# A change to a kernel

A Trainium2 kernel in raw Bass. Each change is traced through the code before it is run; then its result is given, and at the end why.

## The inputs

From the reference program:

~~~python
D_MODEL = 1024
BATCH = 1
SEQ = 256
DEPTH = 2
DEC_BATCH = 1
DEC_SEQ = 256
PAST_LEN = 128
N_EVEN = (DEPTH + 1) // 2
N_ODD = DEPTH // 2
ALPHA = (2.0 * DEPTH) ** 0.25
BETA = (8.0 * DEPTH) ** -0.25
LN_EPS = 1e-5
D_FF = 2816
CONV_W = 4
CONV_PAD_LEFT = 2
ML_WIDTH = D_MODEL
ML_HEADS = 4
ML_DH = ML_WIDTH // ML_HEADS
ML_QKV_BLOCK = 4
ML_NBLK = ML_WIDTH // ML_QKV_BLOCK
ML_CHUNK = 128
LRU_WIDTH = D_MODEL
LRU_BLOCKS = 16
LRU_BDIM = LRU_WIDTH // LRU_BLOCKS
LRU_C = 8.0
HG_HEADS = 8
HG_DH = 128
HG_WIDTH = HG_HEADS * HG_DH
HG_CHUNK = 16
RET_HEADS = 4
RET_DK = 256
RET_DV = 256
RET_QK_WIDTH = RET_HEADS * RET_DK
RET_WIDTH = RET_HEADS * RET_DV
RET_CHUNK = 128
ROPE_BASE = 10000.0
EVEN_SIZES = [ML_WIDTH, ML_WIDTH, LRU_WIDTH, LRU_WIDTH]
ODD_SIZES = [HG_WIDTH] * 5 + [RET_QK_WIDTH, RET_QK_WIDTH, RET_WIDTH, RET_WIDTH]
EVEN_IN = sum(EVEN_SIZES)
ODD_IN = sum(ODD_SIZES)
kernel_name = 'hybrid_bidir_mlstm_rglru_hgrn2_retnet_encoder'
~~~

The reference program's inputs, by name, type and shape:

~~~text
x_prompt: float32 [1, 256, 1024]
x_sample: float32 [1, 256, 1024]
ffn_a_w_in: float32 [2, 1024, 5632]
ffn_a_w_out: float32 [2, 2816, 1024]
ffn_b_w_in: float32 [2, 1024, 5632]
ffn_b_w_out: float32 [2, 2816, 1024]
ln_g: float32 [2, 3, 1024]
ln_b: float32 [2, 3, 1024]
ev_w_in: float32 [1, 1024, 4096]
ev_w_out: float32 [1, 2048, 1024]
ml_conv_w: float32 [1, 4, 1024]
ml_conv_b: float32 [1, 1024]
ml_wq: float32 [1, 256, 4, 4]
ml_wk: float32 [1, 256, 4, 4]
ml_wv: float32 [1, 256, 4, 4]
ml_w_ig: float32 [1, 2, 3072, 4]
ml_b_ig: float32 [1, 2, 4]
ml_w_fg: float32 [1, 2, 3072, 4]
ml_b_fg: float32 [1, 2, 4]
ml_norm_g: float32 [1, 1024]
lru_conv_w: float32 [1, 4, 1024]
lru_conv_b: float32 [1, 1024]
lru_w_a: float32 [1, 2, 16, 64, 64]
lru_b_a: float32 [1, 2, 1024]
lru_w_x: float32 [1, 2, 16, 64, 64]
lru_b_x: float32 [1, 2, 1024]
lru_lambda: float32 [1, 2, 1024]
od_w_in: float32 [1, 1024, 9216]
od_w_out: float32 [1, 2048, 1024]
hg_lb_logits: float32 [2, 1024]
hg_norm_g: float32 [1, 1024]
ret_norm_g: float32 [1, 1024]
~~~

## The kernel

This version passes the check below. Parts that the changes do not touch are left out, as marked.

~~~python
from contextlib import ExitStack
import concourse.bass as bass
import numpy as np
from concourse import mybir
F32 = mybir.dt.float32
F32R = mybir.dt.float32r
U8 = mybir.dt.uint8
ALU = mybir.AluOpType
ACT = mybir.ActivationFunctionType
P = 128
SEQS, L = 2, 256
T = SEQS * L
SB = L // P
NB = SEQS * SB
D = 1024
KD = D // P
FF = 2816
FT = FF // P
KH = FT // 2
DEPTH = 2
ALPHA = (2.0 * DEPTH) ** 0.25
EPS = 1e-5
IN_SLOTS, OUT_SLOTS = 2 * FT, 2 * KD
EV_SLOTS, OD_SLOTS = 4 * KD, 9 * KD
NH = 4
HT = 2
HG = 8
LEVELS = 7
PAD = 3
AHEAD = (1, 3, 5, 6)
VEC = {}
for _name, _n in (("ln_g", 6 * KD), ("ln_b", 6 * KD), ("ml_cw", 4 * KD), ("ml_cb", KD), ("ml_g", KD),
                  ("lru_cw", 4 * KD), ("lru_cb", KD), ("b_a", 2 * KD), ("b_x", 2 * KD), ("lam", 2 * KD),
                  ("lb", 2 * KD), ("hg_g", KD), ("ret_g", KD)):
    VEC[_name] = sum(n for _, n in VEC.values()), _n
NV = sum(n for _, n in VEC.values())
CON = {}
# ... lines 38 to 40 left out
NC = sum(n for _, n in CON.values())
NO = 2 * L + NH * 3 * P
def build(nc, a):
    off = [(nc.sbuf_base + 63) // 64 * 64]
    def at(name, shape, dt, where):
        return nc.alloc_sbuf_tensor_at(name, shape, dt, offset=where)
    def size(shape, dt):
        n = 1
        for s in shape[1:]:
            n *= s
        return (n * (1 if dt == U8 else 4) + 31) // 32 * 32
    def sb(name, shape, dt=F32, area=off):
        t = at("sb_" + name, shape, dt, area[0])
        area[0] += size(shape, dt)
        assert area[0] <= nc.sbuf_usable_end, (name, area[0], nc.sbuf_usable_end)
        return t
    x = sb("x", [P, KD, T])
    xh = sb("xh", [P, KD, T], F32R)
    xl = sb("xl", [P, KD, T], F32R)
# ... lines 60 to 64 left out
    pmask = sb("pmask", [P, LEVELS, P], U8)
    w4 = sb("w4", [P, 3, KD, 4])
    wg = sb("wg", [P, 3 * KD, 4, NH])
    gb = sb("gb", [NH, 4])
    sel = sb("sel", [NH, NH, P])
    sp = sb("sp", [P, 3, 2 * KD])
    hbias = sb("hbias", [P, 4 * KD])
    lb = sb("lb", [P, 3, KD])
    gT = sb("gT", [P, 2, NB, NH])
    odd_area = [off[0]]
    odc = sb("odc", [P, NO], F32, odd_area)
    ev_area = [off[0]]
    negM = sb("negM", [NH, 2, T], F32, ev_area)
    thr = sb("thr", [NH, 2, T], F32, ev_area)
    free = max(odd_area[0], ev_area[0])
    fa = [free]
    hh = sb("hh", [P, FT, T], F32R, fa)
    hl = sb("hl", [P, FT, T], F32R, fa)
    sg = sb("sg", [P, 2, T], F32, fa)
    hf = sb("hf", [P, 2, T], F32, fa)
    sq = at("sb_sq", [P, KD, T], F32, free)
    mask_f = at("sb_mask_f", [P, LEVELS, P], F32, fa[0] - LEVELS * P * 4)
    ma = [free]
    yhA = sb("yhA", [P, KD, T], F32R, ma)
    ylA = sb("ylA", [P, KD, T], F32R, ma)
    yB = ma[0]
    yhB = sb("yhB", [P, KD, T], F32R, ma)
# ... lines 92 to 133 left out
    TA = sb("TA", [P, 3, T], F32, ha)
    TB = sb("TB", [P, 3, T // 2], F32, ha)
    Lo = sb("Lo", [P, 2, T], F32, ha)
    Up = sb("Up", [P, 2, T], F32, ha)
    KQ = sb("KQ", [P, 2, 2, T], F32, hy)
# ... lines 139 to 155 left out
    rrec = sb("rrec", [P, T], F32, ra)
    def cn(name):
        o, n = CON[name]
        return con[:, o:o + n]
    def vc(name, i, n=1):
        return vec[:, bass.ds(VEC[name][0] + i, n)]
    ident, tri = cn("ident"), cn("tri")
    cos, sin = odc[:, 0:L], odc[:, L:2 * L]
    def seqs(ap):
        return ap.rearrange("p (s t) -> p s t", s=SEQS)
    def blocks(ap):
        return ap.rearrange("p (b t) -> p b t", b=NB)
    def halves(ap, B):
        v = ap.rearrange("p r (n two b) -> p r n two b", two=2, b=B)
        return v[:, :, :, 0, :], v[:, :, :, 1, :]
    def spread(ap, B):
        return ap[:, :, :, None].to_broadcast([P, 2, T // (2 * B), B])
    with ExitStack() as ctx:
        ps = ctx.enter_context(nc.psum_tensor("ps", [P, 8, T], F32))
        def sem(name):
            return ctx.enter_context(nc.semaphore("s_" + name))
        const_in, odd_in, x_in, out_done = sem("const_in"), sem("odd_in"), sem("x_in"), sem("out_done")
        raw_in, bd_in = [sem("raw_in0"), sem("raw_in1")], [sem("bd_in0"), sem("bd_in1")]
        hi_done, lo_done, w_used = sem("hi_done"), sem("lo_done"), sem("w_used")
        prep_d, prep_a = sem("prep_d"), sem("prep_a")
        step_done = sem("step_done")
        y_done, mean_mm, cen_done, sq_done = sem("y_done"), sem("mean_mm"), sem("cen_done"), sem("sq_done")
        var_mm, var_in, rstd_done = sem("var_mm"), sem("var_in"), sem("rstd_done")
        x_done, xh_done, xl_done = sem("x_done"), sem("xh_done"), sem("xl_done")
        silu_done, glu_done, h_done = sem("silu_done"), sem("glu_done"), sem("h_done")
        um_zero, u_ev, c_lin, c_done, bd_done = sem("um_zero"), sem("u_ev"), sem("c_lin"), sem("c_done"), sem("bd_done")
        q_mm, k_mm, v_mm, q_ev, k_ev, v_ev = (sem(n) for n in ("q_mm", "k_mm", "v_mm", "q_ev", "k_ev", "v_ev"))
        vt_mm, vt_ev, gates_mm, gtok_ev, rows_mm = (sem(n) for n in ("vt_mm", "vt_ev", "gates_mm", "gtok_ev", "rows_mm"))
        rows_a, g_done, marg_done, thr_done, gT_mm, gT_ev = (
            sem(n) for n in ("rows_a", "g_done", "marg_done", "thr_done", "gT_mm", "gT_ev"))
# ... lines 191 to 212 left out
        stages = []
        for kind in kinds:
            n0 = sum(own[k] + OUT_SLOTS for k, _, _ in stages)
            stages.append((kind, n0, sum(k == "ffn" for k, _, _ in stages)))
        MIX_EVEN, MIX_ODD = NH + KD, HG + NH
        class Slot:
            def __init__(self, n0, i, per, j):
                self.half, self.par = n0 // 2 + (per // 2) * i + j // 2, j % 2
                self.n = 2 * self.half + self.par
        block = ctx.enter_context(nc.Block())
        @block.sync
        def _(sync):
            def load(src, kt, sl):
                sync.wait_ge(hi_done, sl.n + 1)
                sync.wait_ge(lo_done, sl.n + 1)
                sync.dma_start(raw[:, sl.par, 0:kt * P], src).then_inc(raw_in[sl.par], 16)
            def stream(w, first, n, kt, n0):
                with sync.Fori(0, n // 2) as i:
                    for j in range(2):
                        load(slot_of(w, first + 2 * i + j), kt, Slot(n0, i, 2, j))
            def slot_of(w, n):
                return w[bass.ds(n, 1), :, :].rearrange("a p c -> (a p) c")
            sync.dma_start(x[:], a["x_in"].rearrange("k p t -> p k t")).then_inc(x_in, 16)
            for kind, n0, fi in stages:
                if kind == "ffn":
                    stream(a["w_in"], fi * IN_SLOTS, IN_SLOTS, KD, n0)
                    stream(a["w_out"], fi * OUT_SLOTS, OUT_SLOTS, KH, n0 + IN_SLOTS)
                elif kind == "even":
                    stream(a["w_ev"], 0, 2 * KD, KD, n0)
                    with sync.Fori(0, KD // 2) as i:
                        for j in range(2):
                            for h in range(2):
                                load(slot_of(a["w_ev"], 2 * KD + 4 * i + 2 * j + h), KD,
                                     Slot(n0 + 2 * KD, i, 4, 2 * j + h))
                            sync.wait_ge(lzero, 1)
                            sync.wait_ge(lg_mm, 8 * i + 1)
                            for b in range(2):
                                sync.dma_start(
                                    lbd[64 * b:64 * b + 64, j, :, 64 * b:64 * b + 64],
                                    a["w_lru"][bass.ds(4 * i + 2 * j + b, 1), :, :, :].rearrange(
                                        "a c g d -> (a c) g d")).then_inc(bd_in[j], 16)
                    stream(a["w_evo"], 0, OUT_SLOTS, KD, n0 + EV_SLOTS)
                else:
                    sync.wait_ge(mix_done, MIX_EVEN)
                    sync.dma_start(odc[:], a["odc"]).then_inc(odd_in, 16)
                    stream(a["w_od"], 0, OD_SLOTS, KD, n0)
                    stream(a["w_odo"], 0, OUT_SLOTS, KD, n0 + OD_SLOTS)
            sync.wait_ge(x_done, KD * len(stages))
            sync.dma_start(a["out"].rearrange("k p t -> p k t"), x[:]).then_inc(out_done, 16)
            sync.wait_ge(out_done, 16)
        @block.gpsimd
        def _(pool):
            pool.sem_inc(lo_done, 2)
            pool.sem_inc(lix_done, 1)
            for t, name in ((con, "con"), (vec, "vec"), (mask_f, "pmask"), (w4, "w4"), (wg, "wg"), (gb, "gb"), (sel, "sel")):
                pool.dma_start(t[:], a[name]).then_inc(const_in, 16)
            def lo(kt, sl):
                pool.wait_ge(hi_done, sl.n + 3)
                n = kt * P
                pool.tensor_tensor(wl[:, sl.par, 0:n], raw[:, sl.par, 0:n], wh[:, sl.par, 0:n].bitcast(F32),
                                   ALU.subtract).then_inc(lo_done, 1)
            def los(n, kt, n0):
                with pool.Fori(0, n // 2) as i:
                    for j in range(2):
                        lo(kt, Slot(n0, i, 2, j))
            for kind, n0, fi in stages:
                if kind == "ffn":
                    los(IN_SLOTS, KD, n0)
                    los(OUT_SLOTS, KH, n0 + IN_SLOTS)
                elif kind == "even":
                    los(2 * KD, KD, n0)
                    with pool.Fori(0, KD) as t:
                        for j in range(2):
                            lo(KD, Slot(n0 + 2 * KD, t, 2, j))
                        pool.wait_ge(lt_done, 4 * t + 5)
                        pool.wait_ge(mix_done, NH + t)
                        x_ = lx[:].rearrange("p s t -> p (s t)")[:, None, :].to_broadcast([P, 2, T])
                        pool.tensor_tensor(lix[:], th[:, 1, :, :], x_, ALU.mult).then_inc(lix_done, 1)
                        pool.wait_ge(lix_done, 2 * t + 2)
                        pool.tensor_tensor(lix[:], lix[:], x_, ALU.add).then_inc(lix_done, 1)
                    los(OUT_SLOTS, KD, n0 + EV_SLOTS)
                else:
                    los(OD_SLOTS, KD, n0)
                    los(OUT_SLOTS, KD, n0 + OD_SLOTS)
        @block.tensor
        def _(pe):
            pe.sem_inc(w_used, 2)
            for s in (lg_mm, rvt_mm, a_pv, a_diag_mm):
                pe.sem_inc(s, 1)
            def proj(bank, kt, sl, rh, rl, start=True, stop=True):
                pe.wait_ge(hi_done, sl.n + 3)
                pe.wait_ge(lo_done, sl.n + 3)
                out = ps[:, bank, :]
                for k in range(kt):
                    w_h, w_l = (w[:, sl.par, k * P:k * P + P] for w in (wh, wl))
                    pe.matmul(out, w_l, rh(k), start=start and k == 0, stop=False)
                    pe.matmul(out, w_h, rl(k), start=False, stop=False)
                    mm = pe.matmul(out, w_h, rh(k), start=False, stop=stop and k == kt - 1)
                mm.then_inc(w_used, 1)
            def of_x(bank, sl):
                proj(bank, KD, sl, lambda k: xh[:, k, :], lambda k: xl[:, k, :])
            def ffn_in(fi, n0):
                with pe.Fori(0, FT // 2) as i:
                    for b in range(2):
                        pe.wait_ge(glu_done, FT * fi + 2 * i + b + 1)
                        of_x(2 * b, Slot(n0, i, 4, 2 * b))
                        of_x(2 * b + 1, Slot(n0, i, 4, 2 * b + 1))
            def out_phase(ln, n0, kt, parts):
                pe.matmul(ps[:, 6, :], zeros, x0, start=True, stop=False, skip_group_check=True)
                with pe.Fori(0, KD // 2) as i:
                    for b in range(2):
                        pe.wait_ge(y_done, KD * ln + 2 * i + b + 1)
                        for kh, (rh, rl) in enumerate(parts):
                            proj(4 + b, kt, Slot(n0, i, 4, 2 * b + kh), rh, rl, start=kh == 0, stop=kh == 1)
                    for b in range(2):
                        pe.wait_ge(y_done, KD * ln + 2 * i + b + 3)
                        pe.matmul(ps[:, 6, :], cn("mean_d"),
                                  x[:, bass.ds(2 * i + b, 1), :].rearrange("p a t -> p (a t)"),
                                  start=False, stop=False, skip_group_check=True)
                pe.matmul(ps[:, 6, :], zeros, x0, start=False, stop=True, skip_group_check=True).then_inc(mean_mm, 1)
            zeros = cn("zeros")
            x0 = x[:, 0, :]
            def norm_var(ln):
                for k in range(KD):
                    pe.wait_ge(sq_done, KD * ln + k + 1)
                    mm = pe.matmul(ps[:, 7, :], cn("mean_d"), sq[:, k, :], start=k == 0, stop=k == KD - 1)
                mm.then_inc(var_mm, 1)
            def head_mean(c, bank, src, banked):
                pe.wait_ge(hv_done, c + 1)
                banked()
                for z in range(HT):
                    mm = pe.matmul(ps[:, bank, :], cn("mean_256"), src[:, z, :], start=z == 0, stop=z == HT - 1)
                mm.then_inc(hmean_mm, 1)
            def head_var(c, bank, src):
                pe.wait_ge(hsq_done, c + 1)
                for z in range(HT):
                    mm = pe.matmul(ps[:, bank, :], cn("mean_256"), src(z), start=z == 0, stop=z == HT - 1)
                mm.then_inc(hvar_mm, 1)
            def even(n0):
                for t in range(KD + 2):
# ... lines 353 to 374 left out
                    if 1 <= t <= KD:
# ... lines 376 to 378 left out
                        if m >= 1:
                            pe.wait_ge(q_ev, m)
                        pe.matmul(ps[:, 2, :], bd[:, 0, :], cc[:, m % 2, :], start=True, stop=True).then_inc(q_mm, 1)
                        if m >= 1:
                            pe.wait_ge(k_ev, m)
# ... lines 384 to 454 left out
                def lru(i, j):
                    t = 2 * i + j
                    pe.wait_ge(lu_ev, t + 1)
                    of_x(0, Slot(n1, i, 4, 2 * j))
                    pe.wait_ge(gelu_done, t + 1)
                    of_x(1, Slot(n1, i, 4, 2 * j + 1))
                    pe.wait_ge(lx_done, t + 1)
                    pe.wait_ge(bd_in[j], 32 * (i + 1))
                    for g in range(4):
                        pe.wait_ge(lt_done, 4 * t + 1)
                        pe.matmul(ps[:, 2 + g, :], lbd[:, j, g, :], lx[:].rearrange("p s t -> p (s t)"),
                                  start=True, stop=True).then_inc(lg_mm, 1)
# ... lines 467 to 473 left out
                def front(h):
                    pe.wait_ge(a_i, h + 1)
                    for b_ in range(NB):
                        mm = pe.transpose(ps[:, 3, b_ * P:(b_ + 1) * P], hi_[:, b_ * P:(b_ + 1) * P], ident)
                    mm.then_inc(a_vt_mm, 1)
                def diag(h):
                    pe.wait_ge(a_kq, h + 1)
                    pe.wait_ge(a_off, h + 1)
                    for b_ in range(NB):
                        c = slice(b_ * P, (b_ + 1) * P)
                        mm = pe.matmul(ps[:, 5, c], ks[:, c], hq[:, c], start=True, stop=True)
                    mm.then_inc(a_diag_mm, 1)
# ... lines 486 to 488 left out
                    def nxt(k):
                        pe.wait_ge(*read[k])
                        of_x(hgrn_in[k], Slot(n0, i, 10, 5 * b + 5 + k))
# ... lines 492 to 540 left out
                    def slot(m, bank):
                        of_x(bank, Slot(n1, r, 8, m))
# ... lines 543 to 577 left out
                def turn_v(r, z):
                    pe.wait_ge(rv_ev, HT * r + z + 1)
                    pe.wait_ge(rvt_ev, HT * r + z + 1)
                    for b_ in range(NB):
                        mm = pe.transpose(ps[:, 5, b_ * P:(b_ + 1) * P], rv[:, b_ * P:(b_ + 1) * P], ident)
                    mm.then_inc(rvt_mm, 1)
# ... lines 584 to 588 left out
            for st, (kind, n0, fi) in enumerate(stages):
                pe.wait_ge(xl_done, KD * (st + 1))
                if kind == "ffn":
                    ffn_in(fi, n0)
                    pe.wait_ge(h_done, FT * (fi + 1))
                    out_phase(st, n0 + IN_SLOTS, KH, [
                        (lambda k: hh[:, k, :], lambda k: hl[:, k, :]),
                        (lambda k: hh[:, KH + k, :], lambda k: hl[:, KH + k, :])])
                else:
                    (even if kind == "even" else odd)(n0)
                    mixed += MIX_EVEN if kind == "even" else MIX_ODD
                    pe.wait_ge(mix_done, mixed)
                    out_phase(st, n0 + own[kind], KD, [
                        (lambda k: yhA[:, k, :], lambda k: ylA[:, k, :]),
                        (lambda k: yhB[:, k, :], lambda k: ylB[:, k, :])])
                norm_var(st)
        @block.scalar
        def _(act):
            def split(kt, sl):
                act.wait_ge(raw_in[sl.par], 16 * (sl.half + 1))
                act.wait_ge(w_used, sl.n + 1)
                act.activation(wh[:, sl.par, 0:kt * P], raw[:, sl.par, 0:kt * P], ACT.Copy).then_inc(hi_done, 1)
            def used(sl):
                act.wait_ge(w_used, sl.n + 3)
            def ffn(fi, n0, nxt):
                def tile(i, b, after):
                    split(KD, Slot(n0, i, 4, 2 * b + 1))
                    split(after, Slot(n0, i, 4, 2 * b + 2))
                    used(Slot(n0, i, 4, 2 * b))
                    act.wait_ge(glu_done, FT * fi + 2 * i + b + 1)
                    act.activation(sg[:, b, :], ps[:, 2 * b, :], ACT.Silu).then_inc(silu_done, 1)
                with act.Fori(0, FT // 2 - 1) as i:
                    tile(i, 0, KD)
                    tile(i, 1, KD)
                tile(FT // 2 - 1, 0, KD)
                tile(FT // 2 - 1, 1, KH)
                out_splits(n0 + IN_SLOTS, KH, nxt)
            def out_splits(n0, kt, nxt):
                with act.Fori(0, OUT_SLOTS // 2 - 1) as i:
                    split(kt, Slot(n0, i, 2, 1))
                    split(kt, Slot(n0, i, 2, 2))
                split(kt, Slot(n0, OUT_SLOTS // 2 - 1, 2, 1))
                if nxt:
                    split(KD, Slot(n0, OUT_SLOTS // 2 - 1, 2, 2))
            def layer_norm(ln):
                for k in range(KD):
                    act.wait_ge(cen_done, KD * ln + k + 1)
                    act.activation(sq[:, k, :], x[:, k, :], ACT.Square).then_inc(sq_done, 1)
                act.wait_ge(var_in, ln + 1)
                act.activation(sq[:, 1, :], sq[:, 0, :], ACT.Sqrt).then_inc(rstd_done, 1)
                if ln < len(stages) - 1:
                    halves_of_x(ln)
            def halves_of_x(ln):
                for k in range(KD):
                    act.wait_ge(x_done, KD * ln + k + 1)
                    act.activation(xh[:, k, :], x[:, k, :], ACT.Copy).then_inc(xh_done, 1)
            def head_square(c, src, dst):
                act.wait_ge(hcen_done, c + 1)
                act.activation(dst, src[:], ACT.Square).then_inc(hsq_done, 1)
            def head_rstd(c, r):
                act.wait_ge(hvar_in, c + 1)
                act.activation(r, r, ACT.Sqrt).then_inc(hrstd_done, 1)
            def even(n0):
                for t in range(KD + 2):
                    if t < KD:
# ... lines 654 to 657 left out
                        if t >= 2:
                            act.wait_ge(c_lin, t - 1)
                            act.wait_ge(v_mm, t - 1)
                        act.activation(um[:, t % 2, :, 2:2 + L], seqs(ps[:, t % 2, :]), ACT.Copy).then_inc(u_ev, 1)
                    if t >= 2:
                        m = t - 2
                        act.wait_ge(vt_mm, m + 1)
                        act.activation(vT[:, :, m * P:(m + 1) * P], blocks(ps[:, 5, :]), ACT.Copy).then_inc(vt_ev, 1)
                    if 1 <= t <= KD:
                        m = t - 1
                        act.wait_ge(q_mm, m + 1)
                        act.activation(q_all[:, m, :], ps[:, 2, :], ACT.Copy).then_inc(q_ev, 1)
                        act.wait_ge(k_mm, m + 1)
                        act.activation(k_all[:, m, :], ps[:, 3, :], ACT.Copy, scale=1.0 / 16.0).then_inc(k_ev, 1)
                        act.wait_ge(v_mm, m + 1)
                        act.activation(vf[:, m % 2, :], ps[:, 4, :], ACT.Copy).then_inc(v_ev, 1)
                    if t < KD:
                        act.wait_ge(c_lin, t + 1)
                        act.activation(seqs(cc[:, t % 2, :]), cv[:], ACT.Silu, bias=vc("ml_cb", t)).then_inc(c_done, 1)
                act.wait_ge(gates_mm, 1)
                act.activation(gtok[:].rearrange("p b y h -> p (b y h)"), ps[:, 6, 0:NB * 4 * NH],
                               ACT.Copy).then_inc(gtok_ev, 1)
                for d in range(2):
                    act.wait_ge(rows_mm, 2 * d + 2)
# ... lines 682 to 759 left out
                def front(i, b):
                    h = 2 * i + b
                    used(Slot(n0, i, 10, 5 * b))
                    act.wait_ge(a_diag_mm, h + 1)
                    act.activation(hq[:], ps[:, 0, :], ACT.Sigmoid).then_inc(a_sig, 1)
                    for d in range(2):
                        used(Slot(n0, i, 10, 5 * b + 1 + d))
                        act.activation(TA[:, d, :], ps[:, 1 + d, :], ACT.Sigmoid).then_inc(a_sig, 1)
                    used(Slot(n0, i, 10, 5 * b + 4))
                    act.wait_ge(mix_done, MIX_EVEN + h - 1)
                    act.activation(hgs[:, b % 2, :], ps[:, 4, :], ACT.Sigmoid).then_inc(a_sig, 1)
                    act.activation(hi_[:], ps[:, 3, :], ACT.Copy).then_inc(a_i, 1)
                def mix(i, b, more):
                    h = 2 * i + b
                    def ahead(k):
                        split(KD, Slot(n0, i, 10, 5 * b + 5 + k + 1))
# ... lines 776 to 807 left out
                    def sl(m):
                        return Slot(n1, r, 8, m)
# ... lines 810 to 867 left out
        def _(dve):
            steps = [0]
            def step(ins, n=None):
                steps[0] += 1
                ins.then_inc(step_done, 1)
                dve.wait_ge(step_done, steps[0] + loop[0])
            loop = [0]
            class passes:
                def __init__(self, var, n, per):
                    self.var, self.n, self.per = var, n, per
                def __enter__(self):
                    loop[0], self.at = self.per * self.var, steps[0]
                def __exit__(self, *_):
                    assert steps[0] - self.at == self.per, (steps[0] - self.at, self.per)
                    steps[0] += self.per * (self.n - 1)
                    loop[0] = 0
            def ffn(fi, n0):
                n_ = FT // 2
                with dve.Fori(0, n_) as i, passes(i, n_, 2):
                    for b in range(2):
                        j = 2 * i + b
                        dve.wait_ge(silu_done, FT * fi + j + 1)
                        dve.wait_ge(w_used, Slot(n0, i, 4, 2 * b + 1).n + 3)
                        dve.scalar_tensor_tensor(hf[:, b, :], sg[:, b, :], 0.5, ps[:, 2 * b + 1, :], ALU.mult,
                                                 ALU.mult).then_inc(glu_done, 1)
                        dve.wait_ge(glu_done, FT * fi + j + 3)
                        hh_j = hh[:, bass.ds(j, 1), :].rearrange("p a t -> p (a t)")
                        step(dve.tensor_copy(hh_j, hf[:, b, :]))
                        dve.tensor_tensor(hl[:, bass.ds(j, 1), :].rearrange("p a t -> p (a t)"), hf[:, b, :],
                                          hh_j.bitcast(F32), ALU.subtract).then_inc(h_done, 1)
            def residual(ln, n0):
                with dve.Fori(0, KD // 2) as i:
                    for b in range(2):
                        dve.wait_ge(w_used, Slot(n0, i, 4, 2 * b + 1).n + 3)
                        x_k = x[:, bass.ds(2 * i + b, 1), :].rearrange("p a t -> p (a t)")
                        dve.scalar_tensor_tensor(x_k, x_k, ALPHA, ps[:, 4 + b, :], ALU.mult,
                                                 ALU.add).then_inc(y_done, 1)
            def layer_norm(ln):
                dve.wait_ge(mean_mm, ln + 1)
                for k in range(KD):
                    dve.tensor_tensor(x[:, k, :], x[:, k, :], ps[:, 6, :], ALU.subtract).then_inc(cen_done, 1)
                dve.wait_ge(var_mm, ln + 1)
                step(dve.tensor_scalar(sq[:, 0, :], ps[:, 7, :], EPS, None, ALU.add))
                dve.reciprocal(sq[:, 0, :], sq[:, 0, :]).then_inc(var_in, 1)
                dve.wait_ge(rstd_done, ln + 1)
                for k in range(KD):
                    step(dve.tensor_tensor(x[:, k, :], x[:, k, :], sq[:, 1, :], ALU.mult))
                    dve.tensor_scalar(x[:, k, :], x[:, k, :], vc("ln_g", ln * KD + k), vc("ln_b", ln * KD + k),
                                      ALU.mult, ALU.add).then_inc(x_done, 1)
                    if k >= 1 and ln < len(stages) - 1:
                        low_of_x(ln + 1, k - 1)
                if ln < len(stages) - 1:
                    low_of_x(ln + 1, KD - 1)
            def low_of_x(n, k):
                dve.wait_ge(xh_done, KD * n + k + 1)
                dve.tensor_tensor(xl[:, k, :], x[:, k, :], xh[:, k, :].bitcast(F32), ALU.subtract).then_inc(xl_done, 1)
            def head_cen(c, bank, v):
                dve.wait_ge(hmean_mm, c + 1)
                dve.tensor_tensor(v[:], v[:], ps[:, bank, None, :].to_broadcast([P, HT, T]),
                                  ALU.subtract).then_inc(hcen_done, 1)
            def head_norm(c, bank, v, r, g, tile, z_, yh, yl):
                dve.wait_ge(hvar_mm, c + 1)
                step(dve.tensor_scalar(r, ps[:, bank, :], EPS, None, ALU.add))
                dve.reciprocal(r, r).then_inc(hvar_in, 1)
                dve.wait_ge(hrstd_done, c + 1)
                step(dve.tensor_tensor(v[:], v[:], r[:, None, :].to_broadcast([P, HT, T]), ALU.mult))
# ... lines 934 to 939 left out
                dve.tensor_tensor(yl[:, bass.ds(tile, HT), :], v[:], y_h.bitcast(F32),
                                  ALU.subtract).then_inc(mix_done, 1)
            def conv(src, dst, w, b, t):
                for j in range(4):
                    wj = vc(w, KD * j + t)
                    if j:
                        ins = dve.scalar_tensor_tensor(dst[:], src[:, :, j:j + L], wj, dst[:], ALU.mult, ALU.add)
                    elif b:
                        ins = dve.tensor_scalar(dst[:], src[:, :, 0:L], wj, vc(b, t), ALU.mult, ALU.add)
                    else:
                        ins = dve.tensor_scalar(dst[:], src[:, :, 0:L], wj, None, ALU.mult)
                    if j < 3:
                        step(ins)
                return ins
            def even(n0):
                dve.memset(um[:], 0.0).then_inc(um_zero, 1)
                for t in range(KD):
                    if t >= 1:
                        dve.wait_ge(v_mm, t)
                    for j in range(3):
                        ins = dve.tensor_tensor(bd[:, j, :].rearrange("p (b d) -> p b d", d=4),
                                                w4[:, j, t, None, :].to_broadcast([P, 32, 4]),
                                                cn("bd")[:, :, None].to_broadcast([P, 32, 4]), ALU.mult)
                    ins.then_inc(bd_done, 1)
                    dve.wait_ge(u_ev, t + 1)
                    if t >= 1:
# ... lines 966 to 970 left out
                def scan(dst, d0, d1, op0, op1):
                    for q in range(SEQS):
                        for d in range(2):
                            def way(t_):
                                return t_ if d == 0 else t_[:, ::-1]
                            c = slice(q * L, (q + 1) * L)
                            ins = dve.tensor_tensor_scan(way(dst[:, d, c]), way(d0(d, c)), way(d1(d, c)), 0.0, op0, op1)
                    return ins
# ... lines 979 to 1054 left out
            def odd(n0):
# ... lines 1056 to 1078 left out
                    def pred(l):
                        dve.copy_predicated(hat[:, 0, :, :], pmask[:, l, None, :].to_broadcast([P, NB, P]),
                                            blocks(ps[:, 6 - l % 2, :])).then_inc(a_pred, 1)
                        dve.wait_ge(a_pred, LEVELS * h + l + 1)
# ... lines 1083 to 1124 left out
                def rope(r, bank, dst, done, m):
                    dve.wait_ge(w_used, m.n + 3)
                    t1, t2 = seqs(ps[:, bank, :]), seqs(ps[:, bank + 1, :])
                    co, si = (v[:, None, :].to_broadcast([P, SEQS, L]) for v in (cos, sin))
                    for k, (t_, v) in enumerate(((t1, co), (t2, si), (t1, si), (t2, co))):
                        ins = dve.tensor_tensor(seqs(rt[:, k, :]), t_, v, ALU.mult)
                    step(ins)
                    dve.tensor_tensor(dst[:, 0, :], rt[:, 0, :], rt[:, 1, :], ALU.subtract)
                    dve.tensor_tensor(dst[:, 1, :], rt[:, 2, :], rt[:, 3, :], ALU.add).then_inc(done, 1)
                    dve.wait_ge(done, r + 1)
                dve.wait_ge(odd_in, 16)
                def ret(r):
# ... lines 1137 to 1142 left out
                    for st in range(SB):
                        decay = odc[:, bass.ds(2 * L + 3 * P * r + P * (1 - st), L)]
                        ins = dve.tensor_tensor(ratt[:, :, st, :], ps[:, 6:8, st * L:(st + 1) * L],
                                                decay[:, None, :].to_broadcast([P, SEQS, L]), ALU.mult)
                    ins.then_inc(ratt_done, 1)
                    for z in range(HT):
                        dve.wait_ge(rz_ev, HT * r + z + 1)
# ... lines 1150 to 1153 left out
                    ret(r)
            dve.sem_inc(glu_done, 2)
            dve.sem_inc(a_vin, 1)
            dve.sem_inc(y_done, 2)
            dve.wait_ge(const_in, 16 * 7)
            l0, l1 = vc("lb", 0, KD), vc("lb", KD, KD)
            step(dve.tensor_tensor(lb[:, 2, :], l0, l1, ALU.max))
            dve.tensor_copy(pmask[:], mask_f[:])
            dve.tensor_tensor(lb[:, 0, :], l0, lb[:, 2, :], ALU.subtract)
            dve.tensor_tensor(lb[:, 1, :], l1, lb[:, 2, :], ALU.subtract).then_inc(prep_d, 1)
            dve.tensor_scalar(hbias[:], vec[:, bass.ds(VEC["b_a"][0], 4 * KD)], 0.5, None, ALU.mult)
            dve.wait_ge(prep_a, 3)
            step(dve.tensor_scalar(sp[:, 2, :], vc("lam", 0, 2 * KD), -1.0, 0.0, ALU.mult, ALU.max))
            step(dve.tensor_tensor(sp[:, 0, :], sp[:, 2, :], sp[:, 1, :], ALU.add))
            dve.tensor_scalar(sp[:, 1, :], sp[:, 0, :], -4.0, None, ALU.mult)
            dve.tensor_scalar(sp[:, 2, :], sp[:, 0, :], 4.0, None, ALU.mult)
            dve.wait_ge(prep_a, 4)
            step(dve.tensor_tensor(lb[:, 2, :], lb[:, 0, :], lb[:, 1, :], ALU.add))
            step(dve.reciprocal(lb[:, 2, :], lb[:, 2, :]))
            step(dve.tensor_tensor(lb[:, 0, :], lb[:, 1, :], lb[:, 2, :], ALU.mult))
            step(dve.tensor_scalar(lb[:, 1, :], lb[:, 0, :], -1.0, 1.0, ALU.mult, ALU.add))
            for k in range(KD):
                low_of_x(0, k)
            for st, (kind, n0, fi) in enumerate(stages):
                if kind == "ffn":
                    ffn(fi, n0)
                elif kind == "even":
                    even(n0)
                else:
# ... lines 1183 to 1188 left out
    def put(name, v):
        o, n = CON[name]
        con[:, o:o + n] = v
# ... lines 1192 to 1212 left out
        def both(diff):
            fwd = np.where(diff >= 0, np.exp(np.minimum(diff * lg[h], 0.0)), 0.0)
            bwd = np.where(diff <= 0, np.exp(np.minimum(-diff * lg[NH - 1 - h], 0.0)), 0.0)
            return (fwd + bwd) / np.sqrt(HT * P)
# ... lines 1217 to 1220 left out
    def cols(w):
        return np.asarray(w).reshape(-1, P).T
    def slots(w, kh, tiles):
        k, m = w.shape
        w = w.reshape(kh, k // P // kh, P, m // P, P).transpose(3, 0, 2, 1, 4)[tiles]
        return w.reshape(len(tiles) * kh, P, -1)
    v = {k: np.asarray(w) for k, w in v.items()}
    x_in = np.concatenate([v["x_prompt"][0], v["x_sample"][0]], 0).T.reshape(KD, P, T)
# ... lines 1229 to 1252 left out
def kernel(**inputs):
    import concourse.bacc as bacc
    from concourse.bass_utils import run_bass_kernel_spmd
    arrays = _layout(inputs)
    nc = bacc.Bacc("TRN2", target_bir_lowering=False, num_devices=1)
    aps = {k: nc.dram_tensor(k, w.shape, mybir.dt.from_np(w.dtype), kind="ExternalInput").ap()
           for k, w in arrays.items()}
    aps["out"] = nc.dram_tensor("out", (KD, P, T), F32, kind="ExternalOutput").ap()
    build(nc, aps)
    r = run_bass_kernel_spmd(nc, [arrays], core_ids=[0])
    y = r.results[0]["out"].reshape(D, SEQS, L).transpose(1, 2, 0)
    return np.ascontiguousarray(y[0:1]), np.ascontiguousarray(y[1:2])
~~~

## The check

Each version is built for the chip and then run in the instruction-level simulator with its race detector on. The run must end, and the outputs must be finite and agree with the reference within bounds. A version can fail by a data race, a semaphore race, a deadlock, NaN or inf, wrong values, a read of memory that it has not written, or a refusal by the build. The simulator fills memory that was never written with NaN and refuses most reads of bytes that still belong to an earlier tile.

## Change 1, to the kernel above

~~~diff
--- before.py
+++ after.py
@@ -26,6 +26,7 @@
 HT = 2
 HG = 8
 LEVELS = 7
+POOL_SUBS = 3
 PAD = 3
 AHEAD = (1, 3, 5, 6)
 VEC = {}
@@ -68,6 +69,7 @@
     gb = sb("gb", [NH, 4])
     sel = sb("sel", [NH, NH, P])
     sp = sb("sp", [P, 3, 2 * KD])
+    act_one = sb("act_one", [P, 2])
     hbias = sb("hbias", [P, 4 * KD])
     lb = sb("lb", [P, 3, KD])
     gT = sb("gT", [P, 2, NB, NH])
@@ -82,7 +84,7 @@
     hl = sb("hl", [P, FT, T], F32R, fa)
     sg = sb("sg", [P, 2, T], F32, fa)
     hf = sb("hf", [P, 2, T], F32, fa)
-    sq = at("sb_sq", [P, KD, T], F32, free)
+    lt = at("sb_lt", [P, 4, T], F32, fa[0] - 4 * T * 4)
     mask_f = at("sb_mask_f", [P, LEVELS, P], F32, fa[0] - LEVELS * P * 4)
     ma = [free]
     yhA = sb("yhA", [P, KD, T], F32R, ma)
@@ -179,8 +181,9 @@
         hi_done, lo_done, w_used = sem("hi_done"), sem("lo_done"), sem("w_used")
         prep_d, prep_a = sem("prep_d"), sem("prep_a")
         step_done = sem("step_done")
-        y_done, mean_mm, cen_done, sq_done = sem("y_done"), sem("mean_mm"), sem("cen_done"), sem("sq_done")
+        y_done, mean_mm, sum_done, sq_done = sem("y_done"), sem("mean_mm"), sem("sum_done"), sem("sq_done")
         var_mm, var_in, rstd_done = sem("var_mm"), sem("var_in"), sem("rstd_done")
+        msq_done, m_done, sub_done = sem("msq_done"), sem("m_done"), sem("sub_done")
         x_done, xh_done, xl_done = sem("x_done"), sem("xh_done"), sem("xl_done")
         silu_done, glu_done, h_done = sem("silu_done"), sem("glu_done"), sem("h_done")
         um_zero, u_ev, c_lin, c_done, bd_done = sem("um_zero"), sem("u_ev"), sem("c_lin"), sem("c_done"), sem("bd_done")
@@ -271,18 +274,30 @@
                 n = kt * P
                 pool.tensor_tensor(wl[:, sl.par, 0:n], raw[:, sl.par, 0:n], wh[:, sl.par, 0:n].bitcast(F32),
                                    ALU.subtract).then_inc(lo_done, 1)
-            def los(n, kt, n0):
-                with pool.Fori(0, n // 2) as i:
-                    for j in range(2):
+            def los(n, kt, n0, last):
+                with pool.Fori(0, n // 2 - 1) as i:
+                    for j in range(1, 3):
                         lo(kt, Slot(n0, i, 2, j))
-            for kind, n0, fi in stages:
+                lo(kt, Slot(n0, n // 2 - 1, 2, 1))
+                if last:
+                    lo(last, Slot(n0, n // 2 - 1, 2, 2))
+            def low_of_x(n):
+                for k in range(KD):
+                    pool.wait_ge(xh_done, KD * n + k + 1)
+                    pool.tensor_tensor(xl[:, k, :], x[:, k, :], xh[:, k, :].bitcast(F32),
+                                       ALU.subtract).then_inc(xl_done, 1)
+            pool.wait_ge(x_in, 16)
+            low_of_x(0)
+            lo(KD, Slot(0, 0, 2, 0))
+            for st, (kind, n0, fi) in enumerate(stages):
+                more = st < len(stages) - 1
                 if kind == "ffn":
-                    los(IN_SLOTS, KD, n0)
-                    los(OUT_SLOTS, KH, n0 + IN_SLOTS)
+                    los(IN_SLOTS, KD, n0, KH)
+                    los(OUT_SLOTS, KH, n0 + IN_SLOTS, KD if more else 0)
                 elif kind == "even":
-                    los(2 * KD, KD, n0)
+                    los(2 * KD, KD, n0, KD)
                     with pool.Fori(0, KD) as t:
-                        for j in range(2):
+                        for j in range(1, 3):
                             lo(KD, Slot(n0 + 2 * KD, t, 2, j))
                         pool.wait_ge(lt_done, 4 * t + 5)
                         pool.wait_ge(mix_done, NH + t)
@@ -290,10 +305,15 @@
                         pool.tensor_tensor(lix[:], th[:, 1, :, :], x_, ALU.mult).then_inc(lix_done, 1)
                         pool.wait_ge(lix_done, 2 * t + 2)
                         pool.tensor_tensor(lix[:], lix[:], x_, ALU.add).then_inc(lix_done, 1)
-                    los(OUT_SLOTS, KD, n0 + EV_SLOTS)
+                    los(OUT_SLOTS, KD, n0 + EV_SLOTS, KD if more else 0)
                 else:
-                    los(OD_SLOTS, KD, n0)
-                    los(OUT_SLOTS, KD, n0 + OD_SLOTS)
+                    los(OD_SLOTS, KD, n0, KD)
+                    los(OUT_SLOTS, KD, n0 + OD_SLOTS, KD if more else 0)
+                pool.wait_ge(m_done, st + 1)
+                for k in range(KD - POOL_SUBS, KD):
+                    pool.tensor_tensor(x[:, k, :], x[:, k, :], lt[:, 0, :], ALU.subtract).then_inc(sub_done, 1)
+                if more:
+                    low_of_x(st + 1)
         @block.tensor
         def _(pe):
             pe.sem_inc(w_used, 2)
@@ -318,25 +338,22 @@
                         of_x(2 * b, Slot(n0, i, 4, 2 * b))
                         of_x(2 * b + 1, Slot(n0, i, 4, 2 * b + 1))
             def out_phase(ln, n0, kt, parts):
-                pe.matmul(ps[:, 6, :], zeros, x0, start=True, stop=False, skip_group_check=True)
-                with pe.Fori(0, KD // 2) as i:
+                def tiles(i):
                     for b in range(2):
                         pe.wait_ge(y_done, KD * ln + 2 * i + b + 1)
                         for kh, (rh, rl) in enumerate(parts):
                             proj(4 + b, kt, Slot(n0, i, 4, 2 * b + kh), rh, rl, start=kh == 0, stop=kh == 1)
-                    for b in range(2):
-                        pe.wait_ge(y_done, KD * ln + 2 * i + b + 3)
-                        pe.matmul(ps[:, 6, :], cn("mean_d"),
-                                  x[:, bass.ds(2 * i + b, 1), :].rearrange("p a t -> p (a t)"),
-                                  start=False, stop=False, skip_group_check=True)
-                pe.matmul(ps[:, 6, :], zeros, x0, start=False, stop=True, skip_group_check=True).then_inc(mean_mm, 1)
-            zeros = cn("zeros")
-            x0 = x[:, 0, :]
-            def norm_var(ln):
-                for k in range(KD):
-                    pe.wait_ge(sq_done, KD * ln + k + 1)
-                    mm = pe.matmul(ps[:, 7, :], cn("mean_d"), sq[:, k, :], start=k == 0, stop=k == KD - 1)
-                mm.then_inc(var_mm, 1)
+                tiles(0)
+                for k in range(2):
+                    pe.wait_ge(y_done, KD * ln + k + 3)
+                    mm = pe.matmul(ps[:, 6, :], cn("mean_256"), x[:, k, :], start=k == 0, stop=k == 1)
+                mm.then_inc(mean_mm, 1)
+                with pe.Fori(1, KD // 2) as i:
+                    tiles(i)
+                pe.wait_ge(sum_done, (KD - 1) * (ln + 1))
+                pe.matmul(ps[:, 6, :], cn("mean_d"), lt[:, 0, :], start=True, stop=True).then_inc(mean_mm, 1)
+                pe.wait_ge(sq_done, (KD - 1) * (ln + 1))
+                pe.matmul(ps[:, 7, :], cn("mean_d"), lt[:, 1, :], start=True, stop=True).then_inc(var_mm, 1)
             def head_mean(c, bank, src, banked):
                 pe.wait_ge(hv_done, c + 1)
                 banked()
@@ -601,7 +618,6 @@
                     out_phase(st, n0 + own[kind], KD, [
                         (lambda k: yhA[:, k, :], lambda k: ylA[:, k, :]),
                         (lambda k: yhB[:, k, :], lambda k: ylB[:, k, :])])
-                norm_var(st)
         @block.scalar
         def _(act):
             def split(kt, sl):
@@ -631,11 +647,14 @@
                 if nxt:
                     split(KD, Slot(n0, OUT_SLOTS // 2 - 1, 2, 2))
             def layer_norm(ln):
-                for k in range(KD):
-                    act.wait_ge(cen_done, KD * ln + k + 1)
-                    act.activation(sq[:, k, :], x[:, k, :], ACT.Square).then_inc(sq_done, 1)
+                act.activation(act_one[:, 1:2], act_one[:, 0:1], ACT.Ln)
+                act.wait_ge(mean_mm, 2 * ln + 2)
+                act.activation(lt[:, 2, :], ps[:, 6, :], ACT.Square).then_inc(msq_done, 1)
+                act.activation(lt[:, 0, :], ps[:, 6, :], ACT.Copy).then_inc(m_done, 1)
                 act.wait_ge(var_in, ln + 1)
-                act.activation(sq[:, 1, :], sq[:, 0, :], ACT.Sqrt).then_inc(rstd_done, 1)
+                act.activation(lt[:, 1, :], lt[:, 3, :], ACT.Ln).then_inc(rstd_done, 1)
+                act.wait_ge(rstd_done, 2 * ln + 1)
+                act.activation(lt[:, 3, :], lt[:, 1, :], ACT.Exp, scale=-0.5).then_inc(rstd_done, 1)
                 if ln < len(stages) - 1:
                     halves_of_x(ln)
             def halves_of_x(ln):
@@ -896,31 +915,52 @@
                         dve.tensor_tensor(hl[:, bass.ds(j, 1), :].rearrange("p a t -> p (a t)"), hf[:, b, :],
                                           hh_j.bitcast(F32), ALU.subtract).then_inc(h_done, 1)
             def residual(ln, n0):
-                with dve.Fori(0, KD // 2) as i:
+                S, Q, sq = (lt[:, k, :] for k in range(3))
+                c = ps[:, 6, :]
+                for k in range(2):
+                    dve.wait_ge(w_used, Slot(n0, 0, 4, 2 * k + 1).n + 3)
+                    dve.scalar_tensor_tensor(x[:, k, :], x[:, k, :], ALPHA, ps[:, 4 + k, :], ALU.mult,
+                                             ALU.add).then_inc(y_done, 1)
+                dve.wait_ge(mean_mm, 2 * ln + 1)
+                dve.tensor_tensor(x[:, 0, :], x[:, 0, :], c, ALU.subtract)
+                step(dve.tensor_tensor(x[:, 1, :], x[:, 1, :], c, ALU.subtract))
+                dve.tensor_tensor(S, x[:, 0, :], x[:, 1, :], ALU.add).then_inc(sum_done, 1)
+                dve.tensor_tensor(sq, x[:, 0, :], x[:, 0, :], ALU.mult)
+                step(dve.tensor_tensor(Q, x[:, 1, :], x[:, 1, :], ALU.mult))
+                dve.tensor_tensor(Q, Q, sq, ALU.add).then_inc(sq_done, 1)
+                n_ = KD // 2 - 1
+                with dve.Fori(0, n_) as i, passes(i, n_, 4):
                     for b in range(2):
-                        dve.wait_ge(w_used, Slot(n0, i, 4, 2 * b + 1).n + 3)
-                        x_k = x[:, bass.ds(2 * i + b, 1), :].rearrange("p a t -> p (a t)")
-                        dve.scalar_tensor_tensor(x_k, x_k, ALPHA, ps[:, 4 + b, :], ALU.mult,
-                                                 ALU.add).then_inc(y_done, 1)
+                        k = 2 * i + b + 2
+                        x_k = x[:, bass.ds(k, 1), :].rearrange("p a t -> p (a t)")
+                        step(dve.scalar_tensor_tensor(x_k, x_k, ALPHA, c, ALU.mult, ALU.subtract))
+                        dve.wait_ge(w_used, Slot(n0, i, 4, 2 * b + 5).n + 3)
+                        dve.tensor_tensor(x_k, x_k, ps[:, 4 + b, :], ALU.add).then_inc(y_done, 1)
+                        dve.wait_ge(y_done, KD * ln + k + 3)
+                        dve.wait_ge(sum_done, (KD - 1) * ln + k - 1)
+                        dve.tensor_tensor(S, S, x_k, ALU.add).then_inc(sum_done, 1)
+                        dve.wait_ge(sq_done, (KD - 1) * ln + k - 1)
+                        step(dve.tensor_tensor(sq, x_k, x_k, ALU.mult))
+                        dve.tensor_tensor(Q, Q, sq, ALU.add).then_inc(sq_done, 1)
             def layer_norm(ln):
-                dve.wait_ge(mean_mm, ln + 1)
+                def sub(k):
+                    return dve.tensor_tensor(x[:, k, :], x[:, k, :], ps[:, 6, :], ALU.subtract)
+                dve.wait_ge(mean_mm, 2 * ln + 2)
+                sub(0)
+                dve.wait_ge(msq_done, ln + 1)
+                dve.wait_ge(var_mm, ln + 1)
+                dve.scalar_tensor_tensor(lt[:, 3, :], ps[:, 7, :], EPS, lt[:, 2, :], ALU.add,
+                                         ALU.subtract).then_inc(var_in, 1)
+                for k in range(1, KD - POOL_SUBS):
+                    ins = sub(k)
+                step(ins)
+                dve.wait_ge(rstd_done, 2 * ln + 2)
                 for k in range(KD):
-                    dve.tensor_tensor(x[:, k, :], x[:, k, :], ps[:, 6, :], ALU.subtract).then_inc(cen_done, 1)
-                dve.wait_ge(var_mm, ln + 1)
-                step(dve.tensor_scalar(sq[:, 0, :], ps[:, 7, :], EPS, None, ALU.add))
-                dve.reciprocal(sq[:, 0, :], sq[:, 0, :]).then_inc(var_in, 1)
-                dve.wait_ge(rstd_done, ln + 1)
-                for k in range(KD):
-                    step(dve.tensor_tensor(x[:, k, :], x[:, k, :], sq[:, 1, :], ALU.mult))
+                    if k >= KD - POOL_SUBS:
+                        dve.wait_ge(sub_done, POOL_SUBS * ln + k - (KD - POOL_SUBS) + 1)
+                    step(dve.tensor_tensor(x[:, k, :], x[:, k, :], lt[:, 3, :], ALU.mult))
                     dve.tensor_scalar(x[:, k, :], x[:, k, :], vc("ln_g", ln * KD + k), vc("ln_b", ln * KD + k),
                                       ALU.mult, ALU.add).then_inc(x_done, 1)
-                    if k >= 1 and ln < len(stages) - 1:
-                        low_of_x(ln + 1, k - 1)
-                if ln < len(stages) - 1:
-                    low_of_x(ln + 1, KD - 1)
-            def low_of_x(n, k):
-                dve.wait_ge(xh_done, KD * n + k + 1)
-                dve.tensor_tensor(xl[:, k, :], x[:, k, :], xh[:, k, :].bitcast(F32), ALU.subtract).then_inc(xl_done, 1)
             def head_cen(c, bank, v):
                 dve.wait_ge(hmean_mm, c + 1)
                 dve.tensor_tensor(v[:], v[:], ps[:, bank, None, :].to_broadcast([P, HT, T]),
@@ -1157,6 +1197,7 @@
             dve.sem_inc(y_done, 2)
             dve.wait_ge(const_in, 16 * 7)
             l0, l1 = vc("lb", 0, KD), vc("lb", KD, KD)
+            dve.memset(act_one[:], 1.0)
             step(dve.tensor_tensor(lb[:, 2, :], l0, l1, ALU.max))
             dve.tensor_copy(pmask[:], mask_f[:])
             dve.tensor_tensor(lb[:, 0, :], l0, lb[:, 2, :], ALU.subtract)
@@ -1172,8 +1213,6 @@
             step(dve.reciprocal(lb[:, 2, :], lb[:, 2, :]))
             step(dve.tensor_tensor(lb[:, 0, :], lb[:, 1, :], lb[:, 2, :], ALU.mult))
             step(dve.tensor_scalar(lb[:, 1, :], lb[:, 0, :], -1.0, 1.0, ALU.mult, ALU.add))
-            for k in range(KD):
-                low_of_x(0, k)
             for st, (kind, n0, fi) in enumerate(stages):
                 if kind == "ffn":
                     ffn(fi, n0)
~~~

### Trace

1. The hunks, in order.
   - `POOL_SUBS = 3` and the `[P, 2]` buffer `act_one` are new.
   - `sq` (at `free`) goes. `lt [P, 4, T]` takes the last 8192 bytes of the ffn area.
   - `cen_done` becomes `sum_done`; `msq_done`, `m_done`, `sub_done` are new.
   - Pool: `los` is shifted by one slot, `low_of_x` moves here, and Pool subtracts the mean from x tiles 5 to 7.
   - PE: `out_phase` makes a shift c in bank 6 after two tiles, later the mean (bank 6) and E[x²] (bank 7) from `lt`. `norm_var` goes.
   - ACT: `layer_norm` squares and copies bank 6 into `lt[2]` and `lt[0]`, then does Ln and Exp.
   - DVE: `residual` accumulates S and Q; `layer_norm` is rewritten; `act_one` gets a memset.

2. Space and overlay. `act_one` adds 32 bytes. `sg` and `hf` are 4096 bytes each, so `lt` is exactly those: `lt[0:2]` is `sg`, `lt[2:4]` is `hf`. The ffn readers of both are DVE instructions before `residual`, and the `step` wait on `x[:, 1, :]` in `residual` covers them before its first `lt` write. In the next ffn, ACT writes `sg` after PE's `xl_done` wait, which follows Pool's subs and DVE's `x_done`. `mask_f` shares the tail and is consumed in the prep by `tensor_copy(pmask[:], mask_f[:])`. Mixer buffers in this area are partly left out; PE waits for all of `mix_done` before `out_phase`, and DVE's first `lt` write follows `w_used` from it.

3. `act_one`: does someone write it before `act.activation(act_one[:, 1:2], act_one[:, 0:1], ACT.Ln)`? DVE's `memset(act_one[:], 1.0)` stands before the stepped prep, and ACT reaches its first `layer_norm` only after many DVE increments. Ln(1)=0 is finite. Closed.

4. Pool slots. `los(n)` runs j=1,2 for i=0..n/2-2, then slot n-1, then slot n when `last` is set. With n=16 and slot 0 done beforehand, that covers 1..14, 15 and 16. `Slot(n0, i, 2, 2)` gives half n0//2+i+1, par 0: right. The lru loop ends at t=7, j=2, the first OUT slot, with KD width. Does the new order block? At t, Pool now wants the high split of slot 2t+2 before it forms `lix`. That turns on ACT's order in `lru`, which is left out, so no claim rests on it.

5. Startup. Pool's `low_of_x(0)` waits `x_in` and `xh_done` k+1, needing only ACT's copy of x. PE waits `xl_done` 8. The prep lines of ACT are left out; nothing printed makes a cycle.

6. Shift c. PE does `tiles(0)`, then waits `y_done` KD*ln+3 and +4. With the initial 2, those are tiles 0 and 1 of x. `mean_256` over two 128-row tiles averages 256 features, so c is their mean. DVE waits `mean_mm` 2*ln+1; the second matmul of the phase brings 2*ln+2. PE's `tiles(1)` needs `y_done` KD*ln+3, already met. No cycle.

7. Counts in `residual`. `sum_done` gets 1 for the first pair and 6 for k=2..7, so 7 per norm, matching `(KD - 1) * (ln + 1)`. At k=2 the wait is 7*ln+1; at k=7 it is 7*ln+6, the value after k=6. `sq_done` counts likewise. `passes(i, n_, 4)` sees two steps for each of two b: 4. `Slot(n0, i, 4, 2*b + 5)` at i=0, b=0 is slot 5, the second of tile 2: right.

8. Bank 6 overwrite. c's last reader is the stepped `scalar_tensor_tensor` of k=7, before the last `sum_done`. PE writes the mean over c only after that. Closed by `pe.wait_ge(sum_done, (KD - 1) * (ln + 1))`.

9. What orders ACT's write of `lt[2]` against DVE's scratch? In `residual`, `S, Q, sq = (lt[:, k, :] for k in range(3))`, so `sq` is `lt[:, 2, :]`. The last trip, k=7, ln=0:
   - `dve.tensor_tensor(S, S, x_k, ALU.add).then_inc(sum_done, 1)` brings `sum_done` to 7.
   - Only then come `dve.wait_ge(sq_done, 6)`, `step(dve.tensor_tensor(sq, x_k, x_k, ALU.mult))` (writes `lt[2]`) and `Q + sq` (reads `lt[2]`, `sq_done` to 7).
   - PE at `sum_done` 7 issues the mean matmul, which increments `mean_mm` to 2. PE's wait on `sq_done` 7 stands after that matmul.
   - ACT passes `act.wait_ge(mean_mm, 2 * ln + 2)` and runs `act.activation(lt[:, 2, :], ps[:, 6, :], ACT.Square)`.
   
   ACT's earlier waits, in `out_splits`, are on `raw_in` and `w_used`; even the last split needs only `w_used`. None comes from DVE's square or Q. So ACT's write of `lt[2]` and DVE's write and read of it are unordered. The Trainium skill's overview page says engines run in parallel and synchronize only through semaphores, so nothing else orders them.

10. Same gap in x. Pool waits `m_done` st+1, which comes from ACT's Copy behind the same `mean_mm`. It then writes `x[:, 7, :]`, while DVE's `x_k * x_k` of k=7 still needs the old value; no `sq_done` stands on that path. A second unordered pair, later than the first.

11. Bank 6 readers. After `mean_mm` 2*ln+2 DVE runs `sub(0)` on `ps[:, 6, :]` while ACT reads the same bank for Square and Copy. No semaphore separates them. The Trainium skill's PSUM page states that ScalarE and VectorE reads of one bank and quadrant at once also raise a collision. This is another conflict of the same class, whether or not the simulator models reads.

12. The rest. `lt[0]`: PE has read S before ACT's Copy, by `mean_mm`. `lt[1]`: PE's read of Q ends before `var_mm`, then `var_in`, then ACT's Ln. `lt[3]`: DVE writes the variance, ACT's Ln reads it, Exp rewrites it after `rstd_done` 2*ln+1, DVE waits 2*ln+2. The arithmetic is E[x²]+EPS minus m², then exp(-0.5 ln): a right rstd. `scalar_tensor_tensor` has one PSUM tensor input, which is legal. Pool touches only SBUF.

13. Weighing. The first fault met is in the first norm, at the last residual tile: DVE's `sq` and ACT's Square share `lt[2]` with no semaphore path, on every schedule, followed by Pool's write of x tile 7 and the shared reads of bank 6. Values might survive a lucky timing, but a detector working from ordering should report it. The forecast is a data race.

Verdict before the run: it fails with a data race (chance of passing: 6 in 100).

### Result

The version failed with a data race.

~~~text
PsumBankConflict: PSUM bank conflict (core 0): Activation READ(ps) and the earlier DVE READ(ps) both use PSUM bank 6, partitions 0-31, and nothing orders them: the earlier instruction is DVE instruction #119 and engine Activation is only synchronized with DVE instructions through #116.
Prior Instruction I-7854 : DVE TensorTensor wait:S[s_mean_mm]>=2 out=[dt.float32@sb_x_49_set:[[4096, 128], [1, 512]]] in=[dt.float32@sb_x_49_set:[[4096, 128], [1, 512]], dt.float32@ps_set+3072:[[4096, 128], [1, 512]]] op=AluOpType.subtract 
Current Instruction I-6123 : ACT Activation wait:S[s_mean_mm]>=2 out=[dt.float32@sb_lt_74_set+1024:[[2048, 128], [1, 512]]] in=[dt.float32@ps_set+3072:[[4096, 128], [1, 512]], 0, 1, 0] func=ActivationFunctionType.Square  update:S[s_msq_done]++1
Prior Instruction Traceback:
  File
~~~

## Trying a fix

Step 11 found it: DVE #119 is `sub(0)`, Activation's Square shares bank 6, both only after `s_mean_mm` >= 2. DVE needs `m_done` first. "Through #116" also fits steps 9 and 10; ACT waiting `sq_done` cures both, since Pool follows `m_done`. The traceback is cut.

~~~diff
--- before.py
+++ after.py
@@ -650,4 +650,5 @@
                 act.activation(act_one[:, 1:2], act_one[:, 0:1], ACT.Ln)
                 act.wait_ge(mean_mm, 2 * ln + 2)
+                act.wait_ge(sq_done, (KD - 1) * (ln + 1))
                 act.activation(lt[:, 2, :], ps[:, 6, :], ACT.Square).then_inc(msq_done, 1)
                 act.activation(lt[:, 0, :], ps[:, 6, :], ACT.Copy).then_inc(m_done, 1)
@@ -947,4 +948,5 @@
                     return dve.tensor_tensor(x[:, k, :], x[:, k, :], ps[:, 6, :], ALU.subtract)
                 dve.wait_ge(mean_mm, 2 * ln + 2)
+                dve.wait_ge(m_done, ln + 1)
                 sub(0)
                 dve.wait_ge(msq_done, ln + 1)
~~~

ACT's Square now follows DVE's last use of `lt[2]`, Pool's subtraction follows through `m_done`, and DVE reads bank 6 only after ACT's Copy. The counts are 7 and 1 per norm. No cycle arises: the residual ends without ACT's norm, and the Copy needs nothing from DVE's norm. The main risk is a later fault, likely Pool's shifted slots against ACT's left-out order in `lru`. Chance of passing: 77 in 100.

The patched version passed the check.

The run confirms that the two waits order the bank 6 reads, `lt[2]` and x tile 7, without deadlock; neither wait was tested alone, and nothing ran on a chip. The patch cures the fault, giving up the overlap of `sub(0)` with ACT's reads. "DVE reads bank 6 only after ACT's Copy" holds in `layer_norm`; `residual` reads c earlier. The forecast's `lru` risk was a guess at left-out lines and did not occur.

## Why change 1 failed

The rule is on the PSUM page of the Trainium skill: two engines on one bank and quadrant at once collide, reads against reads included. Before the change only DVE read bank 6 in the norm; ACT squared `x[:, k, :]` from SBUF after `cen_done`.

A run on a chip would be harmed if the two reads overlap: that page measured wrong data and `PSUM_COLLISION` for such a pair. This kernel's timing there was not run.

The trace in hindsight. The verdict was right, with a different pair in the lead. The reported pair is step 11's, placed last of three.

Step 13 is false in "The first fault met is in the first norm, at the last residual tile: DVE's `sq` and ACT's Square share `lt[2]`": the checker reported the bank 6 reads first.

The gaps of steps 9 and 10 are real by the code but were not reported.

The result settles step 11's doubt: the checker does model reads. Step 4 left ACT's `lru` order open; the patched version passed with Pool's shifted slots in place.

To carry over. When a change lets two of TensorE, ScalarE and VectorE access the same PSUM bank and quadrant, check that a semaphore orders the two accesses, since two reads conflict too. Two engines that wait on one matmul semaphore are not ordered against each other by it. Also check which producer instructions come after the increment that released the matmul.
